# A change to a kernel

A Trainium2 kernel in raw Bass. Each change is traced through the code before it is run; then its result is given, and at the end why.

## The inputs

From the reference program:

~~~python
D_MODEL = 1024
BATCH = 1
SEQ = 1024
DEPTH = 1
DEC_BATCH = 8
DEC_SEQ = 4
PAST_LEN = 8192
PAGE_SIZE = 128
D_MIX = D_MODEL
D_POOL = D_MIX // 2
POOL_WINDOWS = (2, 4, 8, 16)
POOL_GROUP = D_POOL // len(POOL_WINDOWS)
POOL_STATE = max(POOL_WINDOWS) - 1
D_CONV = D_MIX - D_POOL
CONV_WIDTH = 31
CONV_STATE = CONV_WIDTH - 1
D_IN = D_POOL + 2 * D_CONV
D_PLE = 256
N_KEYS = 128
N_EXPERTS = N_KEYS * N_KEYS
PEER_HEADS = 8
PEER_TOPK = 16
D_KEY = 256
D_HALF = D_KEY // 2
TOK_BLOCK = 128
EPS = 1e-6
kernel_name = 'hymba_pool_conformer_peer_decoder_step'
_drawn_inputs = setup_inputs
def setup_inputs(seed: int = 0) -> dict:
    key = jax.random.key(seed)
    ks = jax.random.split(key, 32)
    nrm = lambda k, shape, s: jax.random.normal(k, shape, jnp.float32) * s
    gain = lambda k, shape: 1.0 + 0.05 * jax.random.normal(k, shape, jnp.float32)
    return {
        'x_prompt': nrm(ks[0], (BATCH, SEQ, D_MODEL), 1.0),
        'x_sample': nrm(ks[1], (DEC_BATCH, DEC_SEQ, D_MODEL), 1.0),
        'state_pool': nrm(ks[2], (DEPTH, DEC_BATCH, POOL_STATE, D_POOL), 1.0),
        'state_conv': nrm(ks[3], (DEPTH, DEC_BATCH, CONV_STATE, D_CONV), 0.5),
        'p_prompt': nrm(ks[4], (DEPTH, BATCH, SEQ, D_PLE), 1.0),
        'p_sample': nrm(ks[5], (DEPTH, DEC_BATCH, DEC_SEQ, D_PLE), 1.0),
        'g_mix': gain(ks[6], (DEPTH, D_MODEL)),
        'w_in': nrm(ks[7], (DEPTH, D_MODEL, D_IN), D_MODEL ** -0.5),
        'w_pool': nrm(ks[8], (DEPTH, len(POOL_WINDOWS), POOL_GROUP, POOL_GROUP), POOL_GROUP ** -0.5),
        'pool_scale': gain(ks[9], (DEPTH, D_POOL)),
        'w_dw': nrm(ks[10], (DEPTH, CONV_WIDTH, D_CONV), CONV_WIDTH ** -0.5),
        'b_dw': nrm(ks[11], (DEPTH, D_CONV), 0.02),
        'ln_g': gain(ks[12], (DEPTH, D_CONV)),
        'ln_b': nrm(ks[13], (DEPTH, D_CONV), 0.02),
        'w_out': nrm(ks[14], (DEPTH, D_MIX, D_MODEL), D_MIX ** -0.5),
        'g_ffn': gain(ks[15], (DEPTH, D_MODEL)),
        'w_q': nrm(ks[16], (DEPTH, D_MODEL, PEER_HEADS * D_KEY), D_MODEL ** -0.5),
        'sub_keys': nrm(ks[17], (DEPTH, PEER_HEADS, 2, N_KEYS, D_HALF), D_HALF ** -0.5),
        'u_tab': nrm(ks[18], (DEPTH, N_EXPERTS, D_MODEL), D_MODEL ** -0.5),
        'v_tab': nrm(ks[19], (DEPTH, N_EXPERTS, D_MODEL), 0.5),
        'g_ple': gain(ks[20], (DEPTH, D_MODEL)),
        'w_ple_gate': nrm(ks[21], (DEPTH, D_MODEL, D_MODEL), D_MODEL ** -0.5),
        'w_ple_proj': nrm(ks[22], (DEPTH, D_PLE, D_MODEL), D_PLE ** -0.5),
        'g_final': gain(ks[23], (D_MODEL,)),
    }
def setup_inputs(seed=0):
    import zlib
    import numpy as np
    out = dict(_drawn_inputs(seed))
    spreads = {}
    factors = {'ln_b': 3.036, 'g_ple': 7.688}
    for name, (base, spread) in spreads.items():
        noise = np.random.default_rng([zlib.crc32(name.encode()), seed]).standard_normal(out[name].shape)
        drawn = base * np.exp(spread * noise) if base else spread * noise
        out[name] = __import__('jax').numpy.asarray(drawn.astype(out[name].dtype))
    for name, factor in factors.items():
        out[name] = (out[name] * factor).astype(out[name].dtype)
    return out
~~~

## The kernel

This version passes the check below. Parts that the changes do not touch are left out, as marked.

~~~python
from contextlib import ExitStack
import concourse.bass as bass
from concourse import mybir
ALU = mybir.AluOpType
ACT = mybir.ActivationFunctionType
AX_X = mybir.AxisListType.X
F32 = mybir.dt.float32
F32R = mybir.dt.float32r
U32 = mybir.dt.uint32
P = 128
D = 1024
DC = D // P
SEQ = 1024
DEC_B, DEC_S = 8, 4
TS = DEC_B * DEC_S
T = SEQ + TS
NTH = 3
TH = T // NTH
NT = SEQ // P + 1
# ... lines 20 to 27 left out
HEADS = 8
TOPK = 16
# ... lines 30 to 32 left out
VEC = {"g_mix": 0, "g_ffn": 8, "g_ple": 16, "g_final": 24, "pool_scale": 32, "b_dw": 36, "ln_g": 40, "ln_b": 44}
# ... lines 34 to 36 left out
        self.eng, self.sem, self.n = eng, sem, 0
# ... lines 38 to 53 left out
    def sb(self, name, shape, dt=F32):
        return self.ctx.enter_context(self.nc.sbuf_tensor(f"{self.name}_{name}", shape, dt))
    def ps(self, name, shape):
        return self.ctx.enter_context(self.nc.psum_tensor(f"{self.name}_{name}", shape, F32))
    def sem(self, name):
        s = self.ctx.enter_context(self.nc.semaphore(f"{self.name}_{name}"))
        ENDED.append(s)
        return s
# ... lines 62 to 70 left out
def flat(ap):
    return ap.rearrange("p a b -> p (a b)")
# ... lines 73 to 80 left out
def front(nc, io, M):
    with Phase(nc, "fr") as ph:
# ... lines 83 to 87 left out
        early = flat(M.mix[:, :, :])
# ... lines 89 to 94 left out
        sig = ph.sb("sig", [P, T])
        tapped = ph.sb("tapped", [P, DEC_B, DEC_S, TAPS])
        count, first = ph.sb("count", [P, MC, 16]), ph.sb("first", [P, 16])
        val, gate = ph.ps("val", [P, NTH, 512]), ph.ps("gate", [P, NTH, 512])
        small = ph.ps("small", [P, 2, 512])
        turned = [x[:, 0:2, :].rearrange("p a (c e) -> p (a c) e", c=4) for x in (val, gate)]
        spread = [x[:, 2, 0:P] for x in (val, gate)]
# ... lines 102 to 113 left out
        squared, rooted, inverted = ph.sem("squared"), ph.sem("rooted"), ph.sem("inverted")
        x_turned, x_out, x_spread, x_made = ph.sem("x_turned"), ph.sem("x_out"), ph.sem("x_spread"), ph.sem("x_made")
        cleared, prefixed, counted = ph.sem("cleared"), ph.sem("prefixed"), ph.sem("counted")
        sigmoid, gated, conved, saved = ph.sem("sigmoid"), ph.sem("gated"), ph.sem("conved"), ph.sem("saved")
# ... lines 118 to 287 left out
        def _(pe):
            def turn(i):
# ... lines 290 to 293 left out
                for c in range(DC):
                    rows = xin[:, i, c * P:(c + 1) * P] if i < n_tiles else xlast[:, c * P:(c + 1) * P]
# ... lines 296 to 471 left out
class SquareSum:
    def __init__(self, nc, ph, M, buffers):
        self.nc, self.M, self.buffers = nc, M, buffers
        self.squared, self.summed = ph.sem("sq_squared"), ph.sem("sq_summed")
# ... lines 476 to 484 left out
    def add(self, dve, i, b):
# ... lines 486 to 492 left out
        self.cols = w.rearrange("(c p) e -> p c e", p=P)
# ... lines 494 to 534 left out
def three_pass(nc, out, w_hi, w_lo, x_hi, x_lo, th, first=True, final=True):
    cols = slice(th * TH, (th + 1) * TH)
# ... lines 537 to 539 left out
        last = nc.tensor.matmul(out, w_lo[:, c, :], x_hi[:, c, cols], start=False, stop=(final and c == DC - 1))
    return last
def out_projection(nc, M, ws):
    with Phase(nc, "op") as ph:
        x_hi, x_lo = ph.sb("x_hi", [P, DC, T], F32R), ph.sb("x_lo", [P, DC, T], F32R)
        out = [ph.ps(f"out{b}", [P, NTH, 512]) for b in range(2)]
        added = ph.sems("added", 2)
# ... lines 547 to 565 left out
        def _(pe):
            start_free(pe, added)
            pe.wait_ge(ws.split[0], 2)
            for th in range(NTH):
                cols = slice(th * TH, (th + 1) * TH)
# ... lines 571 to 596 left out
N_TILES = SEQ // P
U_RING = 8
V_RING = 7
DIAGS = 8
AHEAD = 2
KEPT = 4
PACK = P // TS
PROMPT_BLOCKS = N_TILES * HEADS
BLOCKS = PROMPT_BLOCKS + HEADS // PACK
HALVES = 2 * HEADS
FIRST = 3
UNITS = 3 * HALVES
EARLY = 8
WQ_RING = 3
HALF_D = D // 2
def unit(s):
    if s < HALVES:
        return s, s, 0, range(0, FIRST)
    half, sub = divmod(s - HALVES, 2)
# ... lines 616 to 621 stand in the diff
        wq = ph.sb("wq", [P, WQ_RING, DC, P])
        keysT = ph.sb("keysT", [P, HALVES, P])
        qT = ph.sb("qT", [P, 2, 3 * P])
        score = ph.sb("score", [P, 2, 3, NKEYS])
# ... lines 626 to 631 left out
        u_row = [ph.sb(f"u_row{r}", [P, D]) for r in range(U_RING)]
        v_row = [ph.sb(f"v_row{r}", [P, D]) for r in range(V_RING)]
        diag = ph.sb("diag", [P, DIAGS, P])
# ... lines 635 to 640 left out
        coef = [ph.sb(f"coef{b}", [P, TOPK]) for b in range(2)]
        few = ph.sb("few", [TS, 2, HEADS, TOPK])
        few_expo, few_norm = ph.sb("few_expo", [TS, HEADS, TOPK]), ph.sb("few_norm", [TS, HEADS])
        few_idx = [ph.sb(f"few_idx{b}", [P, TOPK], U32) for b in range(2)]
        few_gate = [ph.sb(f"few_gate{b}", [P, TOPK]) for b in range(2)]
        fold, repeat = ph.sb("fold", [P, TS]), ph.sb("repeat", [TS, P])
        few_x, few_total = ph.sb("few_x", [P, DC, P]), ph.sb("few_total", [P, P])
        product = [M.total[:, 0:D], ph.sb("product", [P, D])[:, :]]
        g_ffn, g_last = ph.sb("g_ffn", [P, D]), ph.sb("g_last", [P, D])
        std, rstd = ph.sb("std", [P, NT]), ph.sb("rstd", [P, NT])
# ... lines 651 to 656 stand in the diff
        q_ps = ph.ps("q", [P, HALF_D])
        s_ps = ph.ps("s", [P, HALF_D])
        sv, si = lists[:, 0], lists[:, 1]
        xg, w_gate = M.mix, flat(M.mix[:, :, :])[:, 0:DC * D].rearrange("p (c e) -> p c e", c=DC)
# ... lines 661 to 666 stand in the diff
        u_in, v_in = ph.sems("u_in", U_RING), ph.sems("v_in", V_RING)
        ranked, dotted, v_summed = ph.sem("ranked"), ph.sem("dotted"), ph.sem("v_summed")
        shifted, exped, gelued, coefed, diaged = ph.sem("shifted"), ph.sem("exped"), ph.sem("gelued"), ph.sem("coefed"), ph.sem("diaged")
        g_in, meaned, rooted, inverted, folded = ph.sem("g_in"), ph.sem("meaned"), ph.sem("rooted"), ph.sem("inverted"), ph.sem("folded")
        x_turned, x_scaled, h_kept = ph.sem("x_turned"), ph.sem("x_scaled"), ph.sem("h_kept")
        added, squared, rooted3, inverted3 = ph.sem("added"), ph.sem("squared"), ph.sem("rooted3"), ph.sem("inverted3")
        x2_turned, x2_out, p_in, p_turned, p_out = ph.sem("x2_turned"), ph.sem("x2_out"), ph.sem("p_in"), ph.sem("p_turned"), ph.sem("p_out")
        gate_in, ple_in, gate_ready = ph.sem("gate_in"), ph.sem("ple_in"), ph.sem("gate_ready")
        gated, sigmoid, mixed, x4_made = ph.sem("gated"), ph.sem("sigmoid"), ph.sem("mixed"), ph.sem("x4_made")
        rooted4, inverted4, y_made, stored = ph.sem("rooted4"), ph.sem("inverted4"), ph.sem("y_made"), ph.sem("stored")
# ... lines 677 to 691 stand in the diff
        def _(sp):
            sp.dma_start(v_row[0][:, :].rearrange("p (a c) -> p a c", c=P), io["sub_keys"][0, 0:4].rearrange("h s k c -> k (h s) c")).then_inc(keys_in[0], 16)
            for n in range(2):
                sp.dma_start(wq[:, n], wq_cols[:, :, n * P:(n + 1) * P]).then_inc(wq_in[n], 16)
            sp.dma_start(v_row[1][:, :].rearrange("p (a c) -> p a c", c=P), io["sub_keys"][0, 4:8].rearrange("h s k c -> k (h s) c")).then_inc(keys_in[1], 16)
# ... lines 697 to 701 left out
            sp.wait_ge(q_done, UNITS)
            for c in range(DC):
                sp.dma_start(w_gate[:, c, :], io["w_ple_gate"][0, c * P:(c + 1) * P, :]).then_inc(gate_in, 16)
            sp.wait_ge(scored, UNITS)
            sp.dma_start(w_ple, io["w_ple_proj"][0].rearrange("(k p) e -> p k e", p=P)).then_inc(ple_in, 16)
            for e in range(NT):
                if e >= 1:
                    sp.wait_ge(p_turned, e)
                source = io["p_prompt"][0, 0, e * P:(e + 1) * P, :] if e < N_TILES else io["p_sample"][0].rearrange("b s e -> (b s) e")
# ... lines 711 to 719 stand in the diff
            def gather(table, row, b, k, landed):
                pool.indirect_dma_start(out=row[:, :], out_offset=None, in_=table, in_offset=bass.IndirectOffsetOnAxis(
                    ap=picks(b)[:, k:k + 1], axis=0)).then_inc(landed, 16)
            for b in range(BLOCKS + 1):
                if b < PROMPT_BLOCKS:
                    pool.wait_ge(ranked, b + 1)
                elif b == PROMPT_BLOCKS:
                    pool.wait_ge(spread_out, 1)
                for k in range(TOPK):
                    n = b * TOPK + k
                    if b < BLOCKS:
                        if n >= U_RING:
                            pool.wait_ge(dotted, n - U_RING + 1)
                        gather(u_tab, u_row[n % U_RING], b, k, u_in[n % U_RING])
# ... lines 734 to 740 stand in the diff
            act.dma_start(g_ffn[:, :], io["g_ffn"][0].partition_broadcast(P)).then_inc(g_in, 16)
            act.dma_start(g_last[:, :], io["g_final"].partition_broadcast(P)).then_inc(g_in, 16)
            def gain(c, cols):
                nc.scalar.activation(xg[:, c, cols], M.hT[:, c, cols], ACT.Copy,
                                     scale=M.vec[:, VEC["g_ffn"] + c:VEC["g_ffn"] + c + 1]).then_inc(gained, 1)
            def query_out(s):
                cols = len(unit(s)[3]) * P if s < HALVES or s % 2 == 0 else 2 * P + TS
# ... lines 748 to 750 left out
                nc.scalar.copy(qT[:, s % 2, 0:cols], q_ps[:, 0:cols]).then_inc(q_out, 1)
            def scores_out(s):
# ... lines 753 to 755 left out
                for j, t in enumerate(unit(s)[3]):
                    last = nc.scalar.activation(score[0:rows(t), s % 2, j, :], s_ps[0:rows(t), j * P:(j + 1) * P], ACT.Copy,
                                                scale=rstd[0:rows(t), t:t + 1])
# ... lines 759 to 766 left out
            def second_moment(t):
                n = rows(t)
                act.wait_ge(added, t + 1)
                if t == 0:
                    act.wait_ge(q_done, UNITS)
                else:
                    act.wait_ge(gated, 2 * t)
                nc.scalar.activation(x2T[0:n], kept(t), ACT.Square,
                                     accum_out=sum3[0:n, t:t + 1]).then_inc(squared, 1)
                act.wait_ge(squared, t + 1)
                nc.scalar.activation(std3[0:n, t:t + 1], sum3[0:n, t:t + 1], ACT.Sqrt, scale=1.0 / D, bias=M.eps[0:n, 0:1]).then_inc(rooted3, 1)
            def gate_weights():
                for c in range(DC):
                    act.wait_ge(gate_in, 16 * DC)
                    nc.scalar.activation(w_gate[:, c, :], w_gate[:, c, :], ACT.Copy,
                                         scale=M.vec[:, VEC["g_ple"] + c:VEC["g_ple"] + c + 1]).then_inc(gate_ready, 1)
            def tokens_out(e):
                act.wait_ge(x2_turned, e + 1)
                nc.scalar.copy(x2T[:, :, 0:rows(e)], turn[:, :, 0:rows(e)]).then_inc(x2_out, 1)
            def embedding_out(e):
                act.wait_ge(p_turned, e + 1)
                nc.scalar.copy(pT[:, :, 0:rows(e)], turn[:, 0:2, 0:rows(e)]).then_inc(p_out, 1)
            def sigmoid_half(e, half):
                n = rows(e)
                act.wait_ge(gated, 2 * e + half + 1)
# ... lines 792 to 805 stand in the diff
            def diagonals(b, ks):
# ... lines 807 to 813 stand in the diff
            for c in range(DC):
                gain(c, slice(0, FIRST * P))
            act.wait_ge(meaned, 1)
            nc.scalar.activation(std[:, :], turn[:, 0, 0:NT], ACT.Sqrt, bias=M.eps[:, 0:1]).then_inc(rooted, 1)
            for r in range(4):
                act.wait_ge(keys_turned, r + 1)
                nc.scalar.copy(keysT[:, 4 * r:4 * r + 4, :], turn[:, 4 * (r % 2):4 * (r % 2) + 4, :]).then_inc(keys_out, 1)
# ... lines 821 to 832 left out
            for b, (t, h) in enumerate(blocks):
# ... lines 834 to 846 left out
                act.wait_ge(coefed, b + 1)
                diagonals(b, range(0, 3))
                s = EARLY + 2 * b
                if s < UNITS:
                    query_out(s)
                    diagonals(b, range(3, 5))
                    scores_out(s)
                    diagonals(b, range(5, 7))
                    query_out(s + 1)
                    diagonals(b, range(7, 9))
                    scores_out(s + 1)
                    diagonals(b, range(9, TOPK))
                else:
# ... lines 860 to 896 stand in the diff
                pe.wait_ge(x_scaled, tiles)
                pe.wait_ge(h_kept, tiles)
                if epilogues > 0:
                    pe.wait_ge(mixed, 2 * epilogues)
            def query(s):
                load, _, at, tiles = unit(s)
                cols = len(tiles) * P if tiles[-1] < N_TILES else 2 * P + TS
                pe.wait_ge(wq_in[load % WQ_RING], 16 * (load // WQ_RING + 1))
                if s >= 1:
                    pe.wait_ge(q_out, s)
                for c in range(DC):
                    if s == 0:
                        pe.wait_ge(gained, c + 1)
                    if s == HALVES and c == 0:
                        pe.wait_ge(gained, 2 * DC)
                    last = nc.tensor.matmul(q_ps[:, 0:cols], wq[:, load % WQ_RING, c, :], xg[:, c, at:at + cols],
                                            start=(c == 0), stop=(c == DC - 1))
                last.then_inc(q_done, 1)
            def scores(s):
                _, half, _, tiles = unit(s)
                pe.wait_ge(q_out, s + 1)
                if s >= 1:
                    pe.wait_ge(score_out, s)
                for j, t in enumerate(tiles):
                    last = nc.tensor.matmul(s_ps[0:rows(t), j * P:(j + 1) * P], qT[:, s % 2, j * P:j * P + rows(t)], keysT[:, half, :],
                                            start=True, stop=True)
                last.then_inc(scored, 1)
            def turn_tokens(t):
                for c in range(DC):
                    source = M.hT[:, c, t * P:(t + 1) * P] if t < N_TILES else few_x[:, c, :]
                    last = nc.tensor.transpose(turn[:, c, :], source, M.ident[:, :])
                last.then_inc(x_turned, 1)
            def turn_second(e):
                n = rows(e)
                pe.wait_ge(added, e + 1)
                for c in range(DC):
                    last = nc.tensor.transpose(turn[:, c, 0:n], kept(e)[0:n, c, :], M.ident[0:n, 0:n])
                last.then_inc(x2_turned, 1)
            def turn_embedding(e):
                n = rows(e)
                pe.wait_ge(p_in, 16 * (e + 1))
                pe.wait_ge(x2_out, e + 1)
                if e == 0:
                    pe.wait_ge(ple_in, 16)
# ... lines 941 to 959 stand in the diff
                last = nc.tensor.matmul(turn[:, 0, t:t + 1], tokens, M.mean_d[:, 0:1], start=True, stop=True)
            last.then_inc(meaned, 1)
            for r in range(4):
                pe.wait_ge(keys_in[r // 2], 16)
                if r == 0:
                    pe.wait_ge(rooted, 1)
                elif r >= 2:
# ... lines 967 to 971 left out
            query(0)
            pe.wait_ge(keys_out, 4)
            scores(0)
            turn_tokens(0)
            for s in range(1, EARLY):
                query(s)
                scores(s)
# ... lines 979 to 1046 stand in the diff
            def pick(s):
                _, half, _, tiles = unit(s)
                dve.wait_ge(score_out, s + 1)
                scores_of = [(score[0:rows(t), s % 2, j, :], rest[0:rows(t), j, :], sv[0:rows(t), t, half, :], top_at[0:rows(t), j, :])
                             for j, t in enumerate(tiles)]
# ... lines 1052 to 1105 left out
            def softmax_sample():
# ... lines 1107 to 1109 left out
                nc.vector.tensor_tensor(few[:, 1, :, :], few_expo[:, :, :], few_norm[:, :].unsqueeze(2).broadcast_to([TS, HEADS, TOPK]),
                                        ALU.mult).then_inc(few_ready, 1)
            def take_spread():
                dve.wait_ge(spread, 1)
                for s in range(PACK):
                    part, at = slice(s * TS, (s + 1) * TS), s * P // PACK
                    for e in range(2):
                        nc.vector.tensor_copy(few_gate[e][part, :], turn[part, 1, at + e * TOPK:at + (e + 1) * TOPK])
                        last = nc.vector.tensor_copy(few_idx[e][part, :], turn[part, 0, at + e * TOPK:at + (e + 1) * TOPK])
# ... lines 1119 to 1125 stand in the diff
                    dve.wait_ge(gelued, b + 1)
                    nc.vector.scalar_tensor_tensor(out=coef[b % 2][:, :], in0=expo[b % KEPT][:, :], scalar=norm[b % KEPT][:, 0:1],
                                                   in1=hact[b % 2][:, :], op0=ALU.mult, op1=ALU.mult).then_inc(coefed, 1)
                else:
                    dve.wait_ge(gelued, b + 1)
                    nc.vector.tensor_tensor(coef[b % 2][:, :], few_gate[b - PROMPT_BLOCKS][:, :], hact[b % 2][:, :], ALU.mult).then_inc(coefed, 1)
            def dots(b, ks):
                for k in ks:
                    n = b * TOPK + k
                    dve.wait_ge(u_in[n % U_RING], 16 * (n // U_RING + 1))
                    if n >= 2:
                        dve.wait_ge(dotted, n - 1)
                    nc.vector.tensor_tensor_reduce(out=product[n % 2], in0=u_row[n % U_RING][:, :], in1=xn[:, :], scale=1.0, scalar=0.0,
# ... lines 1139 to 1147 stand in the diff
                nc.vector.reciprocal(rstd3[0:n, e:e + 1], std3[0:n, e:e + 1]).then_inc(inverted3, 1)
# ... lines 1149 to 1155 stand in the diff
            def finish(e):
                n = rows(e)
# ... lines 1158 to 1164 stand in the diff
                                  M.total[:, SEQ:T].unsqueeze(1).broadcast_to([P, PACK, TS])).then_inc(folded, 1)
            nc.vector.tensor_reduce(fold[:, :], M.ident[:, :].rearrange("p (s m) -> p m s", s=PACK), AX_X, ALU.add)
            nc.vector.tensor_copy(repeat[:, :].rearrange("p (s m) -> p s m", s=PACK),
                                  M.ident[0:TS, 0:TS].unsqueeze(1).broadcast_to([TS, PACK, TS]))
            nc.vector.tensor_copy(few_x[:, :, :].rearrange("p c (s m) -> p c s m", s=PACK),
                                  M.hT[:, :, SEQ:T].unsqueeze(2).broadcast_to([P, DC, PACK, TS])).then_inc(folded, 1)
            dve.wait_ge(rooted, 1)
            nc.vector.reciprocal(rstd[:, :], std[:, :]).then_inc(inverted, 1)
# ... lines 1173 to 1178 left out
            for b, (t, h) in enumerate(blocks):
                if h == 0:
                    dve.wait_ge(x_turned, t + 1)
                    dve.wait_ge(h_kept, t + 1)
                    if b:
                        dve.wait_ge(dotted, TOPK * b)
                    nc.vector.scalar_tensor_tensor(out=xn[:, :], in0=flat(turn[:, :, :]), scalar=rstd[:, t:t + 1], in1=g_ffn[:, :],
                                                   op0=ALU.mult, op1=ALU.mult).then_inc(x_scaled, 1)
                    dve.wait_ge(x_scaled, t + 1)
                if b >= 2:
                    dve.wait_ge(gelued, b - 1)
# ... lines 1190 to 1195 stand in the diff
                    pick(s)
                    dots(b, range(4, 6))
                    pick(s + 1)
                    dve.wait_ge(picked, s + 2)
                else:
                    if h == 1 and t in EARLIER:
                        invert3(EARLIER[t])
# ... lines 1203 to 1209 left out
                    if h == 5 and t in EARLIER:
                        finish(EARLIER[t])
                    if h == 6 and t in NEXT:
                        mix_half(NEXT[t], 0)
                    if h == 7 and t in NEXT:
                        mix_half(NEXT[t], 1)
                        add_mixed(NEXT[t])
# ... lines 1217 to 1224 stand in the diff
                dots(b, range(8, 10))
                if t == N_TILES - 2:
                    rank_sample(h)
                if t == N_TILES - 1 and h == 1:
# ... lines 1229 to 1247 stand in the diff
    ENDED.clear()
    with Phase(nc, "m") as ph:
        M = Memory()
        M.ident, M.iota = ph.sb("ident", [P, P]), ph.sb("iota", [P, P])
        M.mean_d, M.mean_c = ph.sb("mean_d", [P, P]), ph.sb("mean_c", [P, P])
        M.vec = ph.sb("vec", [P, NVEC])
        M.eps = ph.sb("eps", [P, 1])
        M.hT, M.total = ph.sb("hT", [P, DC, T]), ph.sb("total", [P, T])
        M.pool_passed, M.dve_passed = ph.sem("pool_passed"), ph.sem("dve_passed")
        M.mix = ph.sb("mix", [P, DC, T])
# ... lines 1258 to 1273 left out
def kernel(**inputs):
# ... lines 1275 to 1279 left out
    arrays, io = {}, {}
    for name in _INS:
        a = _np.ascontiguousarray(inputs[name])
        arrays[f"in_{name}_dram"] = a
        io[name] = nc.dram_tensor(f"in_{name}_dram", a.shape, _mybir.dt.from_np(a.dtype), kind="ExternalInput").ap()
    for name, shape in _OUTS:
        io[name] = nc.dram_tensor(f"out_{name}_dram", shape, _mybir.dt.float32, kind="ExternalOutput").ap()
# ... lines 1287 to 1289 left out
~~~

## The check

Each version is built for the chip and then run in the instruction-level simulator with its race detector on. The run must end, and the outputs must be finite and agree with the reference within bounds. A version can fail by a data race, a semaphore race, a deadlock, NaN or inf, wrong values, a read of memory that it has not written, or a refusal by the build. The simulator fills memory that was never written with NaN and refuses most reads of bytes that still belong to an earlier tile.

## Change 1, to the kernel above

~~~diff
--- before.py
+++ after.py
@@ -616,6 +616,13 @@
     return HALVES + half, half, (3 + 3 * sub) * P, range(3 + 3 * sub, 6 + 3 * sub)
 def last_unit(load):
     return load if load < HALVES else HALVES + 2 * (load - HALVES) + 1
+VECTOR_KS = {PROMPT_BLOCKS: (2, 5, 8, 11, 14), PROMPT_BLOCKS + 1: (1, 3, 5, 7, 9, 11, 13)}
+def on_vector(n):
+    return n % TOPK in VECTOR_KS.get(n // TOPK, ())
+def tensor_sums(n):
+    return sum(not on_vector(m) for m in range(n))
+def vector_sums(n):
+    return sum(on_vector(m) for m in range(n))
 def experts(nc, io, M):
     with Phase(nc, "ex") as ph:
         lists = ph.sb("lists", [P, 2, NT, HALVES, TOPK])
@@ -651,6 +658,7 @@
         sum3, std3, rstd3 = ph.sb("sum3", [P, NT]), ph.sb("std3", [P, NT]), ph.sb("rstd3", [P, NT])
         sum4, std4, rstd4 = ph.sb("sum4", [P, NT]), ph.sb("std4", [P, NT]), ph.sb("rstd4", [P, NT])
         p_row, pT = ph.sb("p_row", [P, D_PLE]), ph.sb("pT", [P, 2, P])
+        few_pT = ph.sb("few_pT", [P, 2, TS])
         acc = ph.ps("acc", [P, 2, HALF_D])
         xn = ph.ps("xn", [P, D])
         turn = ph.ps("turn", [P, DC, P])
@@ -661,6 +669,10 @@
         w_ple = flat(keysT[:, :, :]).rearrange("p (k e) -> p k e", k=2)
         x2T, sig, y = wq[:, 0], wq[:, 1].rearrange("p c e -> p (c e)"), wq[:, 2].rearrange("p c e -> p (c e)")
         halves = turn[:, :, :].rearrange("p (a c) e -> p a (c e)", a=2)
+        few_turn, few_ple = flat(turn[:, :, :]), xn[:, :].rearrange("p (a c) -> p a c", a=2)
+        few_sig, few_y, few_square = u_row[0], u_row[1], u_row[2]
+        few_sum, few_xT = y, flat(M.mix[:, :, :])[:, DC * D:DC * T].rearrange("p (c e) -> p c e", c=DC)
+        y_of = [y] * (N_TILES - 1) + [u_row[3][:, :]]
         keys_in, keys_turned, keys_out = ph.sems("keys_in", 2), ph.sem("keys_turned"), ph.sem("keys_out")
         wq_in, gained, q_done, q_out = ph.sems("wq_in", WQ_RING), ph.sem("gained"), ph.sem("q_done"), ph.sem("q_out")
         scored, score_out, picked = ph.sem("scored"), ph.sem("score_out"), ph.sem("picked")
@@ -677,15 +689,22 @@
         few_shifted, few_exped, few_ready = ph.sem("few_shifted"), ph.sem("few_exped"), ph.sem("few_ready")
         spread, spread_out = ph.sem("spread"), ph.sem("spread_out")
         order, squared4 = ph.sem("order"), ph.sem("squared4")
+        v_added, few_pled = ph.sem("v_added"), ph.sem("few_pled")
         block = ph.block()
         blocks = [divmod(b, HEADS) for b in range(BLOCKS)]
         u_tab, v_tab = io["u_tab"][0], io["v_tab"][0]
         wq_cols = io["w_q"][0].rearrange("(c p) e -> p c e", p=P)
-        EARLIER, NEXT = {3: 0, 4: 2}, {3: 1, 4: 3, 5: 4, 6: 5, 7: 6}
+        EARLIER, NEXT = {3: 0, 4: 2}, {3: 1, 4: 3, 5: 4, 6: 5, 7: 6, 8: 7}
+        SECOND = {t: 3 if t < N_TILES else 0 for t in range(NT)}
+        TURN_AT = {t: (7, 11) if t < N_TILES else (3, 6) for t in range(NT)}
+        GATE_AT = {t: (4, (0, 4, 8)) if t < N_TILES else (0, (8, 10, 12)) for t in range(NT)}
+        REST_AT = {t: (5, (7, 10, 13)) if t < N_TILES else (1, (0, 4, 8)) for t in range(NT)}
         def picks(b):
             return eidx[b % KEPT] if b < PROMPT_BLOCKS else few_idx[b - PROMPT_BLOCKS]
         def rows(t):
             return P if t < N_TILES else TS
+        def gate_banks(e, half):
+            return (q_ps, s_ps) if e == N_TILES - 1 and half == 1 else (halves[:, 0, :], halves[:, 1, :])
         def kept(t):
             return M.hT[:, :, t * P:(t + 1) * P] if t < N_TILES else few_x[0:TS, :, :]
         @block.sync
@@ -711,9 +730,9 @@
                 sp.dma_start(p_row[0:rows(e), :], source).then_inc(p_in, 16)
                 if e > 0:
                     sp.wait_ge(y_made, e)
-                    sp.dma_start(io["y_prompt"][0, (e - 1) * P:e * P, :], y).then_inc(stored, 16)
+                    sp.dma_start(io["y_prompt"][0, (e - 1) * P:e * P, :], y_of[e - 1]).then_inc(stored, 16)
             sp.wait_ge(y_made, NT)
-            sp.dma_start(io["y_sample"].rearrange("b s d -> (b s) d"), y[0:TS, :]).then_inc(stored, 16)
+            sp.dma_start(io["y_sample"].rearrange("b s d -> (b s) d"), few_y[0:TS, :]).then_inc(stored, 16)
             sp.wait_ge(stored, 16 * NT)
         @block.gpsimd
         def _(pool):
@@ -734,7 +753,10 @@
                     if b > 0:
                         m = n - TOPK
                         if m >= V_RING:
-                            pool.wait_ge(v_summed, m - V_RING + 1)
+                            if on_vector(m - V_RING):
+                                pool.wait_ge(v_added, vector_sums(m - V_RING + 1))
+                            else:
+                                pool.wait_ge(v_summed, tensor_sums(m - V_RING + 1))
                         gather(v_tab, v_row[m % V_RING], b - 1, k, v_in[m % V_RING])
         @block.scalar
         def _(act):
@@ -792,14 +814,14 @@
                 act.wait_ge(inverted3, e + 1)
                 if e > 0:
                     act.wait_ge(x4_made, e)
-                nc.scalar.activation(sig[0:n, half * HALF_D:(half + 1) * HALF_D], halves[0:n, 0, :], ACT.Sigmoid,
+                nc.scalar.activation(sig[0:n, half * HALF_D:(half + 1) * HALF_D], gate_banks(e, half)[0][0:n, :], ACT.Sigmoid,
                                      scale=rstd3[0:n, e:e + 1]).then_inc(sigmoid, 1)
             def last_moment(e):
                 n = rows(e)
                 act.wait_ge(x4_made, e + 1)
                 if e > 0:
                     act.wait_ge(stored, 16 * e)
-                nc.scalar.activation(y[0:n, :].rearrange("p (c e) -> p c e", c=DC), kept(e), ACT.Square,
+                nc.scalar.activation(y_of[e][0:n, :].rearrange("p (c e) -> p c e", c=DC), kept(e), ACT.Square,
                                      accum_out=sum4[0:n, e:e + 1]).then_inc(squared4, 1)
                 act.wait_ge(squared4, e + 1)
                 nc.scalar.activation(std4[0:n, e:e + 1], sum4[0:n, e:e + 1], ACT.Sqrt, scale=1.0 / D, bias=M.eps[0:n, 0:1]).then_inc(rooted4, 1)
@@ -807,7 +829,9 @@
                 t = blocks[b][0]
                 pattern = M.ident if t < N_TILES else fold
                 for k in ks:
-                    n = b * TOPK + k
+                    if on_vector(b * TOPK + k):
+                        continue
+                    n = tensor_sums(b * TOPK + k)
                     if n >= DIAGS:
                         act.wait_ge(v_summed, n - DIAGS + 1)
                     nc.scalar.activation(diag[:, n % DIAGS, 0:rows(t)], pattern[:, :], ACT.Copy, scale=coef[b % 2][:, k:k + 1]).then_inc(diaged, 1)
@@ -860,37 +884,46 @@
                     if h == 0 and t in EARLIER:
                         second_moment(EARLIER[t])
                         tokens_out(EARLIER[t])
-                    if h == 3 and t in NEXT:
-                        second_moment(NEXT[t])
-                        tokens_out(NEXT[t])
-                    for half in range(2):
-                        if h == 1 + half and t in EARLIER:
-                            sigmoid_half(EARLIER[t], half)
-                        if h == 4 + half and t in NEXT:
-                            sigmoid_half(NEXT[t], half)
                     diagonals(b, range(3, 8))
                     if h == 0 and t in EARLIER:
                         embedding_out(EARLIER[t])
-                    if h == 3 and t in NEXT:
+                    if h == SECOND[t] and t in NEXT:
+                        second_moment(NEXT[t])
+                        tokens_out(NEXT[t])
+                    diagonals(b, range(8, 12))
+                    if h == SECOND[t] and t in NEXT:
                         embedding_out(NEXT[t])
-                    if t == N_TILES and h == 1:
-                        second_moment(N_TILES - 1)
-                        tokens_out(N_TILES - 1)
-                    diagonals(b, range(8, 12))
-                    if t == N_TILES and h == 1:
-                        embedding_out(N_TILES - 1)
+                    if h == 1 and t in EARLIER:
+                        sigmoid_half(EARLIER[t], 0)
                     diagonals(b, range(12, TOPK))
+                    if h == 2 and t in EARLIER:
+                        sigmoid_half(EARLIER[t], 1)
+                    if h == GATE_AT[t][0] and t in NEXT:
+                        sigmoid_half(NEXT[t], 0)
+                    if h == REST_AT[t][0] and t in NEXT:
+                        sigmoid_half(NEXT[t], 1)
                 if t < N_TILES and h == 6:
                     keep_tokens(t + 1)
-            sigmoid_half(N_TILES - 1, 0)
-            sigmoid_half(N_TILES - 1, 1)
-            second_moment(N_TILES)
-            tokens_out(N_TILES)
+            act.wait_ge(p_turned, NT)
+            nc.scalar.copy(few_pT[:, :, :], turn[:, 4:6, 0:TS]).then_inc(p_out, 1)
             last_moment(N_TILES - 1)
-            embedding_out(N_TILES)
-            sigmoid_half(N_TILES, 0)
-            sigmoid_half(N_TILES, 1)
-            last_moment(N_TILES)
+            act.wait_ge(added, NT)
+            nc.scalar.activation(few_square[0:TS, :].rearrange("p (c e) -> p c e", c=DC), kept(N_TILES), ACT.Square,
+                                 accum_out=sum3[0:TS, N_TILES:NT]).then_inc(squared, 1)
+            act.wait_ge(x2_turned, NT)
+            nc.scalar.copy(flat(few_xT), few_turn[:, 0:DC * TS]).then_inc(x2_out, 1)
+            act.wait_ge(squared, NT)
+            nc.scalar.activation(std3[0:TS, N_TILES:NT], sum3[0:TS, N_TILES:NT], ACT.Sqrt, scale=1.0 / D, bias=M.eps[0:TS, 0:1]).then_inc(rooted3, 1)
+            for half in range(2):
+                act.wait_ge(gated, 2 * N_TILES + half + 1)
+                act.wait_ge(inverted3, NT)
+                nc.scalar.activation(few_sig[0:TS, half * HALF_D:(half + 1) * HALF_D], acc[0:TS, half, :], ACT.Sigmoid,
+                                     scale=rstd3[0:TS, N_TILES:NT]).then_inc(sigmoid, 1)
+            act.wait_ge(x4_made, NT)
+            nc.scalar.activation(few_square[0:TS, :].rearrange("p (c e) -> p c e", c=DC), kept(N_TILES), ACT.Square,
+                                 accum_out=sum4[0:TS, N_TILES:NT]).then_inc(squared4, 1)
+            act.wait_ge(squared4, NT)
+            nc.scalar.activation(std4[0:TS, N_TILES:NT], sum4[0:TS, N_TILES:NT], ACT.Sqrt, scale=1.0 / D, bias=M.eps[0:TS, 0:1]).then_inc(rooted4, 1)
         @block.tensor
         def _(pe):
             def turn_free(tiles, epilogues):
@@ -941,19 +974,51 @@
                 for k in range(2):
                     last = nc.tensor.transpose(turn[:, k, 0:n], p_row[0:n, k * P:(k + 1) * P], M.ident[0:n, 0:n])
                 last.then_inc(p_turned, 1)
-            def gate(e, half):
+            def gate_part(e, half, part):
                 n, cols = rows(e), slice(half * HALF_D, (half + 1) * HALF_D)
-                if half == 0:
+                if part == 0 and half == 0:
                     pe.wait_ge(p_out, e + 1)
                     if e == 0:
                         pe.wait_ge(gate_ready, DC)
+                elif part == 0 and e < N_TILES - 1:
+                    pe.wait_ge(mixed, 2 * e + 1)
+                gate_out, ple_out = gate_banks(e, half)
+                if part < 2:
+                    for c in range(part * DC // 2, (part + 1) * DC // 2):
+                        nc.tensor.matmul(gate_out[0:n, :], x2T[:, c, 0:n], w_gate[:, c, cols], start=(c == 0), stop=(c == DC - 1))
                 else:
-                    pe.wait_ge(mixed, 2 * e + 1)
+                    for k in range(2):
+                        last = nc.tensor.matmul(ple_out[0:n, :], pT[:, k, 0:n], w_ple[:, k, cols], start=(k == 0), stop=(k == 1))
+                    last.then_inc(gated, 1)
+            def embedding_last():
+                pe.wait_ge(p_in, 16 * NT)
+                pe.wait_ge(mixed, 2 * N_TILES - 1)
+                for k in range(2):
+                    last = nc.tensor.transpose(turn[:, 4 + k, 0:TS], p_row[0:TS, k * P:(k + 1) * P], M.ident[0:TS, 0:TS])
+                last.then_inc(p_turned, 1)
+            def ple_last():
+                pe.wait_ge(p_out, NT)
+                pe.wait_ge(dotted, TOPK * BLOCKS)
+                for half in range(2):
+                    for k in range(2):
+                        last = nc.tensor.matmul(few_ple[0:TS, half, :], few_pT[:, k, :], w_ple[:, k, half * HALF_D:(half + 1) * HALF_D],
+                                                start=(k == 0), stop=(k == 1))
+                last.then_inc(few_pled, 1)
+            def fold_vector_sums():
+                pe.wait_ge(v_added, vector_sums(TOPK * BLOCKS))
+                for half in range(2):
+                    nc.tensor.matmul(acc[0:TS, half, :], fold[:, :], few_sum[:, half * HALF_D:(half + 1) * HALF_D], start=False, stop=False)
+            def gates_last():
+                pe.wait_ge(added, NT)
                 for c in range(DC):
-                    nc.tensor.matmul(halves[0:n, 0, :], x2T[:, c, 0:n], w_gate[:, c, cols], start=(c == 0), stop=(c == DC - 1))
-                for k in range(2):
-                    last = nc.tensor.matmul(halves[0:n, 1, :], pT[:, k, 0:n], w_ple[:, k, cols], start=(k == 0), stop=(k == 1))
-                last.then_inc(gated, 1)
+                    last = nc.tensor.transpose(few_turn[:, c * TS:(c + 1) * TS], few_x[0:TS, c, :], M.ident[0:TS, 0:TS])
+                last.then_inc(x2_turned, 1)
+                pe.wait_ge(x2_out, NT)
+                for half in range(2):
+                    for c in range(DC):
+                        last = nc.tensor.matmul(acc[0:TS, half, :], few_xT[:, c, :], w_gate[:, c, half * HALF_D:(half + 1) * HALF_D],
+                                                start=(c == 0), stop=(c == DC - 1))
+                    last.then_inc(gated, 1)
             pe.wait_ge(folded, 1)
             for t in range(NT):
                 tokens = M.total[:, t * P:(t + 1) * P] if t < N_TILES else few_total[:, :]
@@ -979,68 +1044,69 @@
             for b, (t, h) in enumerate(blocks):
                 s = EARLY + 2 * b
                 done = 0 if t < 3 else 2 * (t - 3) if t < 5 else t - 1
-                if h == 0 and t > 0:
-                    pe.wait_ge(added, t)
                 final = HEADS - 1 if t < N_TILES else HEADS // PACK - 1
                 for k in range(TOPK):
                     n = b * TOPK + k
-                    if k == 0:
-                        if s < UNITS:
+                    if s < UNITS:
+                        if k == 0:
                             query(s)
-                        if h == 0 and t in EARLIER:
+                        if k == 3:
+                            scores(s)
+                        if k == 5:
+                            query(s + 1)
+                        if k == 8:
+                            scores(s + 1)
+                    if t in EARLIER:
+                        e = EARLIER[t]
+                        if h == 0 and k == 0:
                             turn_free(t + 1, done)
-                            turn_second(EARLIER[t])
-                        if h == 3 and t in NEXT:
-                            turn_free(t + 1, NEXT[t])
+                            turn_second(e)
+                        if h == 0 and k == 5:
+                            turn_embedding(e)
+                        if h == 1 and k in (0, 4, 8):
+                            gate_part(e, 0, k // 4)
+                        if h == 2 and k in (7, 10, 13):
+                            gate_part(e, 1, (k - 7) // 3)
+                    if t in NEXT:
+                        e = NEXT[t]
+                        if h == SECOND[t] and k == TURN_AT[t][0]:
+                            turn_free(t + 1, e)
                             if t == N_TILES - 1:
                                 pe.wait_ge(spread_out, 1)
-                            turn_second(NEXT[t])
-                        if h == 1 and t == N_TILES:
-                            turn_free(NT, N_TILES - 1)
-                            turn_second(N_TILES - 1)
-                        for half in range(2):
-                            if h == 1 + half and t in EARLIER:
-                                gate(EARLIER[t], half)
-                            if h == 4 + half and t in NEXT:
-                                gate(NEXT[t], half)
-                        if h == 6 and t < N_TILES:
-                            turn_free(t + 1, 0 if t < 3 else NEXT[t] + 1)
-                            turn_tokens(t + 1)
-                    if k == 3:
-                        if s < UNITS:
-                            scores(s)
-                    if k == 5:
-                        if s < UNITS:
-                            query(s + 1)
-                        if h == 0 and t in EARLIER:
-                            turn_embedding(EARLIER[t])
-                        if h == 3 and t in NEXT:
-                            turn_embedding(NEXT[t])
-                        if h == 1 and t == N_TILES:
-                            turn_embedding(N_TILES - 1)
-                    if k == 8:
-                        if s < UNITS:
-                            scores(s + 1)
-                        if h == 1 and t == N_TILES - 1:
-                            turn_free(N_TILES, N_TILES - 2)
-                            pe.wait_ge(few_ready, 1)
-                            nc.tensor.matmul(flat(turn[:, 0:2, :]), repeat[:, :], few[:, :, :, :].rearrange("p a h k -> p (a h k)"),
-                                             start=True, stop=True).then_inc(spread, 1)
-                    if k == 12 and h == 1 and t == N_TILES:
-                        gate(N_TILES - 1, 0)
-                    pe.wait_ge(diaged, n + 1)
+                            turn_second(e)
+                        if h == SECOND[t] and k == TURN_AT[t][1]:
+                            turn_embedding(e)
+                        if h == GATE_AT[t][0] and k in GATE_AT[t][1]:
+                            gate_part(e, 0, GATE_AT[t][1].index(k))
+                        if h == REST_AT[t][0] and k in REST_AT[t][1]:
+                            gate_part(e, 1, REST_AT[t][1].index(k))
+                    if h == 6 and t < N_TILES and k == 8:
+                        turn_free(t + 1, 0 if t < 3 else NEXT[t] + 1)
+                        turn_tokens(t + 1)
+                    if h == 1 and t == N_TILES - 1 and k == 8:
+                        turn_free(N_TILES, N_TILES - 2)
+                        pe.wait_ge(few_ready, 1)
+                        nc.tensor.matmul(flat(turn[:, 0:2, :]), repeat[:, :], few[:, :, :, :].rearrange("p a h k -> p (a h k)"),
+                                         start=True, stop=True).then_inc(spread, 1)
+                    if h == 0 and k == 0 and t > 0:
+                        pe.wait_ge(added, t)
+                    if b == BLOCKS - 1:
+                        if k == 10:
+                            embedding_last()
+                        if k == 12:
+                            ple_last()
+                        if k == TOPK - 1:
+                            fold_vector_sums()
+                    if on_vector(n):
+                        continue
+                    pe.wait_ge(diaged, tensor_sums(n + 1))
                     pe.wait_ge(v_in[n % V_RING], 16 * (n // V_RING + 1))
                     for half in range(2):
-                        last = nc.tensor.matmul(acc[0:rows(t), half, :], diag[:, n % DIAGS, 0:rows(t)],
+                        last = nc.tensor.matmul(acc[0:rows(t), half, :], diag[:, tensor_sums(n) % DIAGS, 0:rows(t)],
                                                 v_row[n % V_RING][:, half * HALF_D:(half + 1) * HALF_D],
                                                 start=(h == 0 and k == 0), stop=(h == final and k == TOPK - 1))
                     last.then_inc(v_summed, 1)
-            gate(N_TILES - 1, 1)
-            pe.wait_ge(mixed, 2 * N_TILES)
-            turn_second(N_TILES)
-            turn_embedding(N_TILES)
-            gate(N_TILES, 0)
-            gate(N_TILES, 1)
+            gates_last()
         @block.vector
         def _(dve):
             chain = Chain(dve, order)
@@ -1119,7 +1185,7 @@
                 last.then_inc(spread_out, 1)
             def coefficients(b):
                 if b >= 2:
-                    dve.wait_ge(diaged, TOPK * (b - 1))
+                    dve.wait_ge(diaged, tensor_sums(TOPK * (b - 1)))
                 if b < PROMPT_BLOCKS:
                     dve.wait_ge(exped, b + 1)
                     chain.step(nc.vector.reciprocal(norm[b % KEPT][:, :], norm[b % KEPT][:, :]))
@@ -1139,9 +1205,20 @@
                                                    op0=ALU.mult, op1=ALU.add, accum_out=hdot[b % 2][:, k:k + 1]).then_inc(dotted, 1)
             def add_sum(t):
                 n = rows(t)
-                dve.wait_ge(v_summed, TOPK * min(HEADS * (t + 1), BLOCKS))
+                dve.wait_ge(v_summed, tensor_sums(TOPK * min(HEADS * (t + 1), BLOCKS)))
                 dve.wait_ge(h_kept, t + 1)
                 nc.vector.tensor_tensor(kept(t), kept(t), acc[0:n, :, :].rearrange("p a (c e) -> p (a c) e", c=DC // 2), ALU.add).then_inc(added, 1)
+            def add_rows(b, k):
+                n = b * TOPK + k
+                dve.wait_ge(v_in[n % V_RING], 16 * (n // V_RING + 1))
+                if vector_sums(n) == 0:
+                    dve.wait_ge(stored, 16 * (N_TILES - 1))
+                    ins = nc.vector.tensor_scalar(few_sum, v_row[n % V_RING][:, :], coef[b % 2][:, k:k + 1], None, ALU.mult)
+                else:
+                    dve.wait_ge(v_added, vector_sums(n))
+                    ins = nc.vector.scalar_tensor_tensor(out=few_sum, in0=v_row[n % V_RING][:, :], scalar=coef[b % 2][:, k:k + 1],
+                                                         in1=few_sum, op0=ALU.mult, op1=ALU.add)
+                ins.then_inc(v_added, 1)
             def invert3(e):
                 n = rows(e)
                 dve.wait_ge(rooted3, e + 1)
@@ -1149,7 +1226,7 @@
             def mix_half(e, half):
                 n, part = rows(e), sig[0:rows(e), half * HALF_D:(half + 1) * HALF_D]
                 dve.wait_ge(sigmoid, 2 * e + half + 1)
-                nc.vector.tensor_tensor(part, part, halves[0:n, 1, :], ALU.mult).then_inc(mixed, 1)
+                nc.vector.tensor_tensor(part, part, gate_banks(e, half)[1][0:n, :], ALU.mult).then_inc(mixed, 1)
             def add_mixed(e):
                 dve.wait_ge(mixed, 2 * e + 2)
                 nc.vector.tensor_tensor(kept(e), kept(e), sig[0:rows(e), :].rearrange("p (c e) -> p c e", c=DC), ALU.add).then_inc(x4_made, 1)
@@ -1158,7 +1235,7 @@
                 dve.wait_ge(rooted4, e + 1)
                 nc.vector.reciprocal(rstd4[0:n, e:e + 1], std4[0:n, e:e + 1]).then_inc(inverted4, 1)
                 dve.wait_ge(inverted4, e + 1)
-                nc.vector.scalar_tensor_tensor(out=y[0:n, :].rearrange("p (c e) -> p c e", c=DC), in0=kept(e), scalar=rstd4[0:n, e:e + 1],
+                nc.vector.scalar_tensor_tensor(out=y_of[e][0:n, :].rearrange("p (c e) -> p c e", c=DC), in0=kept(e), scalar=rstd4[0:n, e:e + 1],
                                                in1=g_last[0:n, :].rearrange("p (c e) -> p c e", c=DC),
                                                op0=ALU.mult, op1=ALU.mult).then_inc(y_made, 1)
             nc.vector.tensor_copy(few_total[:, :].rearrange("p (s m) -> p s m", s=PACK),
@@ -1190,6 +1267,10 @@
                 dots(b, range(0, 2))
                 if b:
                     coefficients(b - 1)
+                    if b - 1 in VECTOR_KS:
+                        dve.wait_ge(coefed, b)
+                if t > 0 and h == 1:
+                    add_sum(t - 1)
                 dots(b, range(2, 4))
                 s = 2 * AHEAD + 2 * b
                 if s < UNITS:
@@ -1217,8 +1298,6 @@
                     if h == 1 and t - 1 in NEXT:
                         finish(NEXT[t - 1])
                     dots(b, range(4, 6))
-                if t > 0 and h == 1:
-                    add_sum(t - 1)
                 dots(b, range(6, 8))
                 if b + AHEAD < PROMPT_BLOCKS:
                     rank_tile(b + AHEAD)
@@ -1229,19 +1308,36 @@
                     softmax_sample()
                 if t == N_TILES - 1 and h == 3:
                     take_spread()
-                dots(b, range(10, TOPK))
+                for k in range(10, TOPK):
+                    dots(b, range(k, k + 1))
+                    for early in {10: (2, 5), 11: (8,), 13: (11,), 15: (14,)}.get(k, ()):
+                        if b == PROMPT_BLOCKS + 1:
+                            add_rows(b - 1, early)
+                    if k == 12 and b == PROMPT_BLOCKS + 1:
+                        invert3(N_TILES - 1)
             coefficients(BLOCKS - 1)
-            invert3(N_TILES - 1)
-            mix_half(N_TILES - 1, 0)
-            add_sum(N_TILES)
+            dve.wait_ge(coefed, BLOCKS)
+            for k in VECTOR_KS[BLOCKS - 1]:
+                add_rows(BLOCKS - 1, k)
+                if k == 1:
+                    mix_half(N_TILES - 1, 0)
             mix_half(N_TILES - 1, 1)
             add_mixed(N_TILES - 1)
+            add_sum(N_TILES)
             invert3(N_TILES)
             finish(N_TILES - 1)
-            mix_half(N_TILES, 0)
-            mix_half(N_TILES, 1)
-            add_mixed(N_TILES)
-            finish(N_TILES)
+            dve.wait_ge(few_pled, 1)
+            for half in range(2):
+                part = few_sig[0:TS, half * HALF_D:(half + 1) * HALF_D]
+                dve.wait_ge(sigmoid, 2 * N_TILES + half + 1)
+                nc.vector.tensor_tensor(part, part, few_ple[0:TS, half, :], ALU.mult).then_inc(mixed, 1)
+            dve.wait_ge(mixed, 2 * NT)
+            nc.vector.tensor_tensor(kept(N_TILES), kept(N_TILES), few_sig[0:TS, :].rearrange("p (c e) -> p c e", c=DC), ALU.add).then_inc(x4_made, 1)
+            dve.wait_ge(rooted4, NT)
+            nc.vector.reciprocal(rstd4[0:TS, N_TILES:NT], std4[0:TS, N_TILES:NT]).then_inc(inverted4, 1)
+            dve.wait_ge(inverted4, NT)
+            nc.vector.scalar_tensor_tensor(out=few_y[0:TS, :], in0=flat(kept(N_TILES)), scalar=rstd4[0:TS, N_TILES:NT], in1=g_last[0:TS, :],
+                                           op0=ALU.mult, op1=ALU.mult).then_inc(y_made, 1)
 class Memory:
     pass
 def decoder_step(nc, io):
~~~

### Trace

1. The diff in order.
 - New helpers `VECTOR_KS`, `on_vector`, `tensor_sums`, `vector_sums` split the 32 expert rows of blocks 64 and 65 between PE and DVE.
 - New `few_pT`, and views over `turn`, `xn`, `u_row[0..3]`, `wq[:, 2]` and the tail of `M.mix`.
 - New semaphores `v_added` and `few_pled`; `NEXT` gains 8: 7; `SECOND`, `TURN_AT`, `GATE_AT`, `REST_AT` and `gate_banks` appear.
 - SP: stores come from `y_of` and `few_y`.
 - Pool: the v-ring wait becomes `v_added` or `v_summed`.
 - ACT: sigmoid source, moment destination, diagonal numbering, block order and tail change.
 - PE: gates are cut into parts, and the last tile gets its own helpers and tail.
 - DVE: `coefficients`, `add_sum`, `add_rows`, the banks of `mix_half`, the place of `add_sum`, and the tail change.

2. Counts. Block 64 gives DVE k = 2, 5, 8, 11, 14 (5 rows), so PE keeps 11. Block 65 gives DVE 7 rows, and PE keeps 9. `tensor_sums(1056)` = 1024 + 11 + 9 = 1044 and `vector_sums(1056)` = 12. The first PE row (64, 0) has `start=True`, and the last one (65, 15) is not on the vector, so `stop` is reached. The diagonal ring uses `tensor_sums(n) % DIAGS` on both ACT and PE, so slots agree; with n = 1024, both use slot 0.

3. New views. `few_xT` takes elements 8192 to 8448 of `M.mix`, which is 256 = DC*TS, behind the 8192 of `w_gate`. Its writer waits for `x2_turned` NT, which PE raises after all queries. `few_sum` is `wq[:, 2]`, last used as `y`; its first write waits `stored >= 112`, the seven stores of tiles 0 to 6. `y_of[7]` is `u_row[3]`, written after `x4_made` 8, which DVE raises after its last dot. These hold.

4. Does folding DVE's sum work? `few_sum` is a 128-row sum; `fold_vector_sums` multiplies it by `fold`, with `start=False`, inside the open group before row (65, 15). `v_added >= 12` covers all of DVE's rows. The Trainium skill (PSUM page) says a matmul without `first_mm` adds where the bit is set; row (64, 0) opened the same columns in both halves. The values line up.

5. Tile 7's gate. PE at (64, 3) does `turn_free(9, 7)`: `x_scaled` 9 comes from DVE at b = 64, and `mixed` 14 from b = 63. Then `added` 8 comes from `add_sum(7)`, which DVE runs at b = 65 before `dots(b, range(2, 4))`, needing only `v_summed` 1024. ACT's `tokens_out(7)` and `embedding_out(7)` follow diagonals that need no more than 1024 sums: row (64, 10) has index 1031 and waits `v_summed >= 1024`. Then `sigmoid_half(7, 0)` waits `inverted3 >= 8`, raised by `invert3(7)` after dot (65, 12). So ACT and everything behind it depend on DVE reaching k = 12 in block 65. The place of `last_moment(6)` is left out and is not used here.

6. Can DVE reach k = 12 of block 65? Its dots need u rows from Pool. Pool's body per k is: wait `dotted`, gather u row n, then, if `b > 0`, with m = n - 16, wait for the ring slot of m - 7 and gather v row m. Both gathers sit in one in-order instruction stream, so a blocked v wait holds back the next u gather.

7. Pool at b = 65 by hand.
 - k = 0: u row 1040; m = 1024, m - 7 = 1017, block 63, PE's; wait `v_summed >= 1018`. PE passes this.
 - k = 6: m = 1030, m - 7 = 1023; `v_summed >= 1024`. Fine.
 - k = 7: m - 7 = 1024, row (64, 0); `tensor_sums(1025)` = 1025. PE sums it once coefficients(64) and the diagonals exist; DVE makes the coefficients after dots 0 and 1 of block 65.
 - k = 8: m - 7 = 1025, row (64, 1); `v_summed >= 1026`. Fine.
 - k = 9: u row 1049 is gathered, then m = 1033, m - 7 = 1026, row (64, 2). 1026 % 16 = 2 is in `VECTOR_KS[64]`, so Pool waits `v_added >= vector_sums(1027)` = 1.
 - k = 10: u row 1050 is gathered only after that wait passes.

8. Who raises `v_added` first? Only `add_rows` increments it. Its first call is in the DVE loop: `dots(b, range(k, k + 1))`, then `for early in {10: (2, 5), ...}.get(k, ())`, with b = 65. So `add_rows(64, 2)` is issued after dot (65, 10). That dot has `dve.wait_ge(u_in[n % U_RING], 16 * (n // U_RING + 1))` with n = 1050: `u_in[2] >= 2112`. The slot-2 gathers are rows 2, 10, ..., 1042, 1050; 132 gathers give 2112, and row 1050 is the 132nd. Rows up to 1042 give 2096.

9. Could another line break the circle? A `v_added` from block 65's rows comes only after `coefficients(BLOCKS - 1)`, later still. Block 64 has no `add_rows` call in its own iteration, since the condition is `b == PROMPT_BLOCKS + 1`. No other queue gathers u rows. The v row of (64, 2), m = 1026, was gathered at k = 2 of b = 65, so its data is ready; only its consumer is out of reach.

10. The circle is therefore: Pool at (65, 9) waits `v_added >= 1`; DVE at dot (65, 10) waits for u row 1050; row 1050 is behind Pool's wait. With `V_RING = 7` the slot of (64, 9) is the slot of (64, 2), since 1033 % 7 = 1026 % 7 = 4. Timing plays no part.

11. Remaining places, in brief. For tiles 3 to 7 the gate parts keep their waits: part 0 of half 1 waits `mixed >= 2e + 1`, raised by DVE at h = 6, while PE at h = 5 only needs DVE one block ahead. Operands of `add_rows` are SBUF F32 with a [P, 1] scalar, legal on DVE. `few_pT` adds 256 bytes per partition. None of these fails before block 65.

12. Forecast: tiles 0 to 7 run on, then Pool and DVE stop against each other in block 65 on every schedule, and ACT stays at `inverted3 >= 8`. The run should end in a deadlock, with no earlier fault found in the printed lines.

Verdict before the run: it deadlocks (chance of passing: 3 in 100).

### Result

The version deadlocked.

~~~text
DeadlockException: Deadlock detected!
simulate(): machine quiescent with 29 timeline(s) still parked — deadlock:
  Core 0: PL waits for DVE, DVE waits for PL.
  The program has branches, so an instruction said to be still to come may never run.
  Core 0: PL is stuck at I-10454 (RegisterMove, just before kernel.py:740): ex_v_added (Sem244) is 0 and must be >= 1. DVE I-25778 (TensorScalarPtr, kernel.py:1216) would add 1, but comes 4 instructions after I-25774, where DVE is stuck; 11 more instructions would add to it.
  Core 0: DVE is stuck at I-25774 (EventSemaphore, just before kernel.py:1204): ex_u_in2 (Sem188) is 2096 and must be >= 2112. PL I-10459 (DMACopy, kernel.py:740) would add 16, but comes 3 instructions after I-10454, where PL is stuck.
  Core 0: PE is stuck at I-18892 (Matmult, kernel.py:1105): ex_v_in4 (Sem198) is 2352 and must be >= 2368. PL I-10455 (DMACopy, 
~~~

## Trying a fix

Step 10 found it: PL's `ex_v_added` 0 for 1 is the wait for row (64, 2); DVE's `ex_u_in2` 2096 for 2112 is u row 1050. PE's `ex_v_in4` 2352 for 2368 is row (64, 9), whose cut line names PL. Only `add_rows(64, 2)` must precede dot 10.

~~~diff
--- before.py
+++ after.py
@@ -1309,7 +1309,9 @@
                 if t == N_TILES - 1 and h == 3:
                     take_spread()
+                if b == PROMPT_BLOCKS + 1:
+                    add_rows(b - 1, 2)
                 for k in range(10, TOPK):
                     dots(b, range(k, k + 1))
-                    for early in {10: (2, 5), 11: (8,), 13: (11,), 15: (14,)}.get(k, ()):
+                    for early in {10: (5,), 11: (8,), 13: (11,), 15: (14,)}.get(k, ()):
                         if b == PROMPT_BLOCKS + 1:
                             add_rows(b - 1, early)
~~~

After dot 9, row (64, 2) is already gathered and `finish(6)` has been issued, so `add_rows` can release Pool. Later vector waits for (64, 5) and (64, 8) guard u row 1053 and the end of the block; their additions follow dots 10 and 11, early enough. Order and the total of 12 stay. The likely remaining risk is a race or wrong value in the new tail, which the deadlock hid. Chance of passing: 85 in 100.

The patched version passed the check.

The pass confirms that one early `add_rows(b - 1, 2)` releases Pool, and that the new tail held no second fault for the check to find; the patched version was not run on a chip. The patch cures the fault. The split stays; DVE's waits for `stored` and row (64, 2)'s data now precede dot 10, where they followed it. The printed lines show no other place to mend.

## Why change 1 failed

The rule comes from the code and the message: a ring slot's consumer must not stand behind a load that the same issuer makes after waiting for that slot. Before the change Pool waited for v slots on `v_summed` alone, and PE could sum (64, 2) once `coefficients(64)`, issued after dots 0 and 1 of block 65, had led to its diagonal and `add_sum(7)`, then issued after dot 5, had raised `added` to 8. A chip would be harmed too: the Trainium skill, "Debugging Trainium Hangs", names unsatisfiable semaphore waits as a cause of hangs.

The trace in hindsight. The forecast was right and by the true cause. Steps 7, 8 and 10 decided it.

Step 12, "ACT stays at `inverted3 >= 8`", is false. `sigmoid_half` waits for `gated` first, here 15, and PE raises that at (64, 12), beyond its stop at row (64, 9). By the code ACT likely stops at `gated`; the printed message ends before ACT.

Step 11, "raised by DVE at h = 6, while PE at h = 5", given for tiles 3 to 7, fits `NEXT` only. For `EARLIER`, PE meets that wait at h = 2, k = 7, and DVE's mixing is likely in left-out lines.

Step 5, "needing only `v_summed` 1024", omits `h_kept` 8, which DVE had already awaited. Step 7, at k = 7, leaves out that PE also waits for `added` 8 before row (64, 0); DVE raises it in `add_sum(7)`, before dot 2 of block 65, so the outcome is the same.

To carry over. When consumers of a ring move to another engine, run the issuer's in-order stream by hand: for each slot it waits to reuse, check that the releasing instruction does not stand behind a load that the same issuer gathers only after that wait.
